# A change to a kernel

A Trainium2 kernel in raw Bass. Each change is traced through the code before it is run; then its result is given, and at the end why.

## The inputs

From the reference program:

~~~python
D_MODEL = 1024
BATCH = 1
SEQ = 256
DEPTH = 1
DA_HEADS = 4
DA_HEAD_DIM = 64
DA_WIDTH = DA_HEADS * 2 * DA_HEAD_DIM
SB_HEADS = 8
SB_HEAD_DIM = 64
SB_WIDTH = SB_HEADS * SB_HEAD_DIM
ROPE_THETA = 10000.0
Q_BLOCK = 128
IN_SIZES = (DA_WIDTH, DA_WIDTH, DA_WIDTH, SB_WIDTH, SB_WIDTH, SB_WIDTH, D_MODEL, D_MODEL)
IN_WIDTH = 3 * DA_WIDTH + 3 * SB_WIDTH + 2 * D_MODEL
N_EXPERTS = 32
TOP_K = 4
D_FF = D_MODEL
SWIGLU_LIMIT = 7.0
SWIGLU_ALPHA = 1.702
MOE_BLOCK = 256
NORM_EPS = 1e-5
kernel_name = "hybrid_diffattn_stickbreak_moe"
_drawn_inputs = setup_inputs
def setup_inputs(seed: int = 0) -> dict:
    key = jax.random.key(seed)
    ks = jax.random.split(key, 24)
    f32 = jnp.float32
    L, D, E, F = DEPTH, D_MODEL, N_EXPERTS, D_FF
    def nrm(k, shape, scale):
        return jax.random.normal(k, shape, f32) * scale
    return {
        "x": nrm(ks[0], (BATCH, SEQ, D), 1.0),
        "norm_mix_g": 1.0 + nrm(ks[1], (L, D), 0.01),
        "w_in": nrm(ks[2], (L, D, IN_WIDTH), D ** -0.5),
        "lambda_q1": nrm(ks[3], (L, DA_HEAD_DIM), 0.1),
        "lambda_k1": nrm(ks[4], (L, DA_HEAD_DIM), 0.1),
        "lambda_q2": nrm(ks[5], (L, DA_HEAD_DIM), 0.1),
        "lambda_k2": nrm(ks[6], (L, DA_HEAD_DIM), 0.1),
        "da_subln_g": 1.0 + nrm(ks[7], (L, 2 * DA_HEAD_DIM), 0.01),
        "w_da_out": nrm(ks[8], (L, DA_WIDTH, D), DA_WIDTH ** -0.5),
        "w_sb_out": nrm(ks[9], (L, SB_WIDTH, D), SB_WIDTH ** -0.5),
        "w_o": nrm(ks[10], (L, D, D), D ** -0.5),
        "norm_ffn_g": 1.0 + nrm(ks[11], (L, D), 0.01),
        "w_router": nrm(ks[12], (L, D, E), D ** -0.5),
        "b_router": nrm(ks[13], (L, E), 0.01),
        "w_gate": nrm(ks[14], (L, E, D, F), D ** -0.5),
        "b_gate": nrm(ks[15], (L, E, F), 0.01),
        "w_up": nrm(ks[16], (L, E, D, F), D ** -0.5),
        "b_up": nrm(ks[17], (L, E, F), 0.01),
        "w_down": nrm(ks[18], (L, E, F, D), F ** -0.5),
        "b_down": nrm(ks[19], (L, E, D), 0.01),
        "norm_final_g": 1.0 + nrm(ks[20], (D,), 0.01),
    }
def setup_inputs(seed=0):
    import zlib
    import numpy as np
    out = dict(_drawn_inputs(seed))
    spreads = {}
    factors = {'lambda_q2': 25.781,
     'da_subln_g': 3.667,
     'b_gate': 21.592,
     'b_up': 31.649,
     'b_down': 51.857,
     'norm_final_g': 200.0,
     'norm_ffn_g': 3.603,
     'b_router': 2.703}
    for name, (base, spread) in spreads.items():
        noise = np.random.default_rng([zlib.crc32(name.encode()), seed]).standard_normal(out[name].shape)
        drawn = base * np.exp(spread * noise) if base else spread * noise
        out[name] = __import__('jax').numpy.asarray(drawn.astype(out[name].dtype))
    for name, factor in factors.items():
        out[name] = (out[name] * factor).astype(out[name].dtype)
    return out
~~~

## The kernel

This version passes the check below. Parts that the changes do not touch are left out, as marked.

~~~python
from contextlib import ExitStack
import numpy as np
import concourse.bass as bass
import concourse.mybir as mybir
from concourse.alu_op_type import AluOpType as ALU
F32 = mybir.dt.float32
BF16 = mybir.dt.bfloat16
I32 = mybir.dt.int32
ACT = mybir.ActivationFunctionType
AX = mybir.AxisListType
P = 128
T = 256
NT = T // P
D = 1024
KC = D // P
# ... lines 16 to 18 left out
W512 = 512
E = 32
FF = 1024
TOP_K = 4
SLOTS = T // 4
ROUNDS = T // SLOTS
PAIRS = E // 2
PAIRS_PER_ITER = 2
ITERS = PAIRS // PAIRS_PER_ITER
SLOTS_AT_ALL = 12
SLOT_COLS = 4096
HEAD_LOADS = 14
LOADS_PER_PAIR = 12
LOADS_PER_ITER = PAIRS_PER_ITER * LOADS_PER_PAIR
# ... lines 33 to 36 left out
FIRST_COLS = T + W512
NEXT = E + 2
BQ = FF // (P // E)
NORM_EPS = 1e-5
# ... lines 41 to 57 left out
    for at in (1, T + 2):
# ... lines 59 to 69 left out
class Steps:
    def __init__(self, engine, semaphore, base=0):
        self.engine, self.semaphore, self.base, self.n = engine, semaphore, base, 0
    def step(self, instruction):
        instruction.then_inc(self.semaphore, 1)
        self.n += 1
    def settle(self):
        self.engine.wait_ge(self.semaphore, self.base + self.n)
QB, KB, VB, QA, KA, VA, GA0, GA1, GB0, GB1 = range(10)
STEP_OF_SLOT = [QB, KB, VB, QA, KA, VA, GA0, GA1, GB0, GB1]
HEAD_SLOT = {1: 1, 2: 2, 3: 3, 4: 4, 5: 5, 6: 6, 7: 7, 8: 1, 9: 2, 10: 3, 11: 5, 12: 4, 13: 6}
# ... lines 81 to 84 left out
    return 2 if n in HEAD_BEFORE else 1
def seven_banks(k):
# ... lines 87 to 93 stand in the diff
UNITS = LOADS_PER_PAIR // 2
START_FILL = 8
ASIDE_LOAD, ASIDE_FROM = 3, 3 * D
# ... lines 97 to 102 stand in the diff
def build(nc, x_d, first_d, lam_q1, lam_k1, lam_q2, lam_k2, subln_g, norm_ffn_g, w_router, b_router, b_gate, b_up,
          b_down4, norm_final_g, head_d, experts_d, const_d, out_d):
    ctx = ExitStack()
    with ctx:
        def sb(name, cols, dt=F32):
            return ctx.enter_context(nc.sbuf_tensor(name, [P, cols], dt))
        def sem(name):
            return ctx.enter_context(nc.semaphore(name))
        ring = sb("ring", SLOTS_AT_ALL * SLOT_COLS)
        def whole(s):
            at = SLOT_OF.index(s)
            return ring[:, at * SLOT_COLS:(at + 1) * SLOT_COLS]
# ... lines 115 to 119 left out
        xT_r = sb("xT", D)
# ... lines 121 to 147 left out
        x3 = x_t[:, :].rearrange("p (a n) -> p a n", a=NT)
        assert SLOT_OF.index(4) == SLOT_OF.index(10) + 1
        first = ring[:, SLOT_OF.index(10) * SLOT_COLS:SLOT_OF.index(10) * SLOT_COLS + KC + KC * FIRST_COLS]
# ... lines 151 to 175 left out
        xT = xT_r[:, :].rearrange("p (c s) -> p c s", c=KC)
        kbT = r_kv[:, 0:1024].rearrange("p (c t) -> p c t", c=4)
        vb3 = r_kv[:, 1024:2048].rearrange("p (a n) -> p a n", a=NT)
        out_w = [slot(HEAD_SLOT[12 + half], KC, W512) for half in range(2)]
        (w11, w12), (w21, w22) = [[out_w[half][:, 4 * k:4 * k + 4, :] for half in range(2)] for k in range(2)]
        w_sum2 = [r[:, :].rearrange("p (c n) -> p c n", c=2) for r in (g_r, xT_r)]
        (m11, m12), (m21, m22) = [[mixT[:, 4 * k:4 * k + 4, a * P:(a + 1) * P] for k in range(2)] for a in range(NT)]
# ... lines 183 to 188 stand in the diff
        bpart = [r[:, lo:lo + BQ].bitcast(BF16).rearrange("p (w n) -> p w n", w=2)
                 for r, lo in ((r_tb, 0), (r_wt, 0), (r_wt, BQ))]
# ... lines 191 to 226 left out
        ssq, table_junk, std, rstd = (small[:, 2 * k:2 * k + 2] for k in range(4))
# ... lines 228 to 235 left out
        nrd = small[:, 104:108]
        eps = small[:, 108:109]
# ... lines 238 to 244 stand in the diff
        sel_r, gs_r, gT_r = sb("sel", NT * P), sb("gs", NT * P), sb("g_T", NT * P)
        s_sel = sel_r[:, :].rearrange("p (a s) -> p a s", a=NT)
# ... lines 247 to 254 left out
        aside_w = aside.rearrange("p (k n) -> p k n", k=2)
# ... lines 256 to 264 left out
        ps = ctx.enter_context(nc.psum_tensor("ps", [P, 8 * W512], F32))
        def bank(b, n=1):
            return ps[:, b * W512:(b + n) * W512]
# ... lines 268 to 271 left out
        Y_B = 4
        slot_loaded = [sem(f"slot_loaded{s}") for s in range(SLOTS_AT_ALL)]
        unit_loaded = [sem(f"unit_loaded{m}") for m in range(UNITS)]
# ... lines 275 to 281 stand in the diff
        w_sums, m_sums, out_read = sem("w_sums"), sem("m_sums"), sem("out_read")
# ... lines 283 to 286 left out
        ld_bd4, ld_gfin, ld_bias, ld_bias3 = sem("ld_bd4"), sem("ld_gfin"), sem("ld_bias"), sem("ld_bias3")
        stored = sem("stored")
# ... lines 289 to 291 left out
        rstd_ready = sem("rstd_ready")
# ... lines 293 to 314 left out
        bias_parts, nr_ready, ssq1_ready, ssq2_ready = (sem(n) for n in (
# ... lines 316 to 328 stand in the diff
            engine.wait_ge(nr_ready, 1)
            rounds = engine.value_load(nr_i[0:1, 0:1], min_val=1, max_val=ROUNDS)
            with engine.If(rounds > 1):
# ... lines 332 to 343 left out
        def _(sp_):
            def load_first():
                for c in range(KC):
                    lo = KC + c * FIRST_COLS if c else 0
                    hi = KC + (c + 1) * FIRST_COLS
                    sp_.dma_start(first[:, lo:hi], first_d[:, lo:hi]).then_inc(ld_first[c], 16)
            def small_loads():
                sp_.dma_start(cst2, const_d[:, C_SEED:C_KEEP]).then_inc(ld_const, 16)
                sp_.dma_start(rope_t, const_d[:, C_ROPE:C_ROPE + 2 * T]).then_inc(ld_const, 16)
                sp_.dma_start(iota, const_d[:, C_IOTA:C_IOTA + SLOTS]).then_inc(ld_const, 16)
# ... lines 354 to 369 left out
            for n in HEAD_ORDER:
# ... lines 371 to 381 left out
                sp_.dma_start(whole(HEAD_SLOT[n]), head_v[n - 1]).then_inc(slot_loaded[HEAD_SLOT[n]], 16)
            def load_half(row, p, first_pair=False):
                m, odd = divmod(p, 2)
                cols = slice(odd * SLOT_COLS, (odd + 1) * SLOT_COLS)
                sp_.dma_start(whole(SLOT_OF[p]), experts_v[row][:, cols]
                              ).then_inc(unit_loaded[m] if odd and not first_pair else slot_loaded[SLOT_OF[p]], 16)
            def load_columns(row, p, lo, hi, loaded):
                at = (p % 2) * SLOT_COLS
                sp_.dma_start(whole(SLOT_OF[p])[:, lo:hi], experts_v[row][:, at + lo:at + hi]).then_inc(loaded, 16)
            def load_unit(row, m):
                sp_.dma_start(unit(m), experts_v[bass.ds(row, 1)].rearrange("k p n -> (k p) n")
                              ).then_inc(unit_loaded[m], 16)
# ... lines 394 to 397 left out
            def load_by_halves(row, p):
                load_columns(row, p, 0, SLOT_COLS // 2, closing_rows[p])
                load_columns(row, p, SLOT_COLS // 2, SLOT_COLS,
                             unit_loaded[p // 2] if p % 2 else slot_loaded[SLOT_OF[p]])
            def load_iteration(i, it, opening=False, closing=False):
                for q in range(PAIRS_PER_ITER):
                    if i is None and q == 0:
                        continue
# ... lines 406 to 417 stand in the diff
                        if n == PAIRS_PER_ITER and m == 0:
                            for p, loaded in enumerate((third_even, unit_loaded[0])):
                                sp_.wait_ge(load_used, n * LOADS_PER_PAIR + p + 1)
                                load_columns(row, p, 0, SLOT_COLS, loaded)
# ... lines 422 to 433 stand in the diff
                                             unit_loaded[m])
                                continue
# ... lines 436 to 441 stand in the diff
                                load_last(row)
                            else:
                                load_half(row, p)
# ... lines 445 to 448 left out
            for p in range(lower):
                sp_.wait_ge(*slot_free[SLOT_OF[p]])
# ... lines 451 to 457 left out
            sp_.wait_ge(*slot_free[HEAD_SLOT[13]])
# ... lines 459 to 463 left out
            sp_.wait_ge(*slot_free[SLOT_OF[LOADS_PER_PAIR - 1]])
# ... lines 465 to 471 left out
            load_iteration(1, 1, opening=True)
            with sp_.Fori(2, ITERS - 1) as i:
                load_iteration(i, i)
            load_iteration(ITERS - 1, ITERS - 1, closing=True)
# ... lines 476 to 487 stand in the diff
            nc.gpsimd.memset(ones, 1.0)
# ... lines 489 to 504 left out
            pool.wait_ge(ld_gfin, 16)
            for a in range(NT):
                pool.wait_ge(y_added, a + 1)
                nc.gpsimd.tensor_tensor(xg[:, a * W512:(a + 1) * W512], x3[:, a, 0:W512], gfin[:, 0:W512],
                                        ALU.mult).then_inc(fin_g, 1)
        @block.scalar
        def _(act):
# ... lines 512 to 617 left out
            nc.scalar.activation(oT[:, 0:2, :], bank(4).rearrange("p (c t) -> p c t", c=2), ACT.Copy,
                                 scale=g_sub8).then_inc(oT_act, 1)
# ... lines 620 to 627 left out
            def router_input(a, b, turn):
                act.wait_ge(tx_done, turn)
# ... lines 630 to 636 left out
            nc.scalar.activation(sq_junk, x3[:, 0, :], ACT.Square, accum_out=ssq[:, 0:1]).then_inc(ssq2_ready, 1)
# ... lines 638 to 641 left out
            nc.scalar.activation(sq_junk[:, 0:W512], x3[:, 1, W512:D], ACT.Square,
                                 accum_out=ssq_half).then_inc(ssq2_ready, 1)
            router_input(1, 1, 3)
            act.wait_ge(ssq2_ready, 2)
            for k, total in enumerate((ssq_third, ssq[:, 1:2])):
                act.wait_ge(x1, 3 + k)
                act.wait_ge(ssq2_ready, 2 + k)
                nc.scalar.activation(sq_junk[:, 0:T], x3[:, 1, k * T:(k + 1) * T], ACT.Square,
                                     accum_out=total).then_inc(ssq2_ready, 1)
            act.wait_ge(ssq2_ready, 4)
            act.wait_ge(bias_ready, 1)
            nc.scalar.activation(std[:, 1:2], ssq[:, 1:2], ACT.Sqrt, scale=1.0 / D, bias=root_bias).then_inc(std2_ready, 1)
# ... lines 654 to 659 stand in the diff
                nc.scalar.activation(table_junk, ones_row, ACT.Sqrt)
            def expert_iteration(i, it, closing=False):
                for q in range(PAIRS_PER_ITER):
                    n = it * PAIRS_PER_ITER + q
                    first, second = pair_bank(q), pair_bank(q + 1)
                    act.wait_ge(g_clipped, n + 1)
                    nc.scalar.activation(sg_s, g_s, ACT.Sigmoid, scale=ALPHA).then_inc(sig_ready, 1)
# ... lines 667 to 669 left out
                    nc.scalar.copy(g_T, bank(first)[:, 0:T]).then_inc(gt_ready, 1)
                    for b in range(2):
                        act.wait_ge(ht_done, n * 2 + b + 1)
                        nc.scalar.copy(hTm[:, 4 * b:4 * b + 4, :],
                                       bank(second + b).rearrange("p (c s) -> p c s", c=4)).then_inc(hT_ready, 1)
                    used = it * LOADS_PER_ITER + LOADS_PER_PAIR * (q + 1)
                    act.wait_ge(load_used, used + LOADS_PER_PAIR - 2)
                    nc.scalar.copy(o_s[:, 0:W512], bank(first)).then_inc(o_ready, 1)
                    if closing and q == PAIRS_PER_ITER - 1:
                        act.wait_ge(load_used, used + LOADS_PER_PAIR - 1)
                        nc.scalar.copy(o_s[:, W512:W512 + W256], bank(first + 1)[:, 0:W256]).then_inc(o_third, 1)
                        act.wait_ge(load_used, used + LOADS_PER_PAIR)
                        nc.scalar.copy(o_s[:, W512 + W256:D], bank(second)[:, 0:W256]).then_inc(o_ready, 1)
                    else:
                        act.wait_ge(load_used, used + LOADS_PER_PAIR)
                        nc.scalar.copy(o_s[:, W512:D], bank(first + 1)).then_inc(o_ready, 1)
            with act.Fori(0, ITERS - 1) as i:
# ... lines 687 to 710 stand in the diff
            for c in range(KC):
# ... lines 712 to 722 left out
            nc.vector.tensor_tensor(sums[0], sums[0], sums[1], ALU.add).then_inc(summed, 1)
# ... lines 724 to 741 left out
            for k in range(2):
                nc.vector.tensor_tensor_reduce(
                    out=r_w[:, 2048 + k * HD:2048 + (k + 1) * HD], in0=lam_in[:, 2 * k * HD:(2 * k + 1) * HD],
                    in1=lam_in[:, (2 * k + 1) * HD:(2 * k + 2) * HD], scale=1.0, scalar=0.0, op0=ALU.mult, op1=ALU.add,
                    accum_out=lam4[:, k:k + 1]).then_inc(lam_dot, 1)
# ... lines 747 to 1185 left out
            def gathered_part(n_value, part, done):
                b, chunks = GATHER_PARTS[part]
                lo, hi = chunks[0], chunks[-1] + 1
# ... lines 1189 to 1195 left out
            for a in range(NT):
                dve.wait_ge(ex_ready, a + 1)
                own.step(nc.vector.tensor_tensor_reduce(out=ex[:, a, :], in0=ex[:, a, :], in1=mask[:, a, :], scale=1.0,
                                                        scalar=0.0, op0=ALU.mult, op1=ALU.add,
                                                        accum_out=rt[:, 6 + a:7 + a]))
# ... lines 1201 to 1221 left out
            def expert_iteration(i, it, closing=False):
                steps = Steps(dve, dve_own, it * DVE_STEPS_PER_ITER + base)
                for q in range(PAIRS_PER_ITER):
                    n = it * PAIRS_PER_ITER + q
                    pair = i * PAIRS_PER_ITER + q
                    first, second = pair_bank(q), pair_bank(q + 1)
                    dve.wait_ge(load_used, it * LOADS_PER_ITER + LOADS_PER_PAIR * (q + 1) + 4)
                    nc.vector.tensor_scalar(g_s, bank(first, 2), LIMIT, None, ALU.min).then_inc(g_clipped, 1)
# ... lines 1230 to 1237 left out
                    dve.wait_ge(sig_ready, n + 1)
                    steps.step(nc.vector.tensor_tensor(g_s, g_s, sg_s, ALU.mult))
# ... lines 1240 to 1249 stand in the diff
                        nc.vector.scalar_tensor_tensor(out=g_s[:, cols], in0=u_s[:, cols], scalar=1.0, in1=g_s[:, cols],
                                                       op0=ALU.add, op1=ALU.mult).then_inc(act_ready, 1)
                    if not (closing and q == PAIRS_PER_ITER - 1):
                        gathered(n + 2, first)
                assert steps.n == DVE_STEPS_PER_ITER
            dve.wait_ge(sc_done, SC_AHEAD)
            with dve.Fori(0, ITERS - 1) as i:
                expert_iteration(i, i)
            expert_iteration(ITERS - 1, ITERS - 1, closing=True)
            def next_round(r):
                nc.vector.tensor_scalar(rkx, rkx, -float(SLOTS), None, ALU.add).then_inc(rank_moved, 1)
                dve.wait_ge(rank_moved, r)
# ... lines 1262 to 1295 stand in the diff
            def wait_slot(n):
                pe.wait_ge(slot_loaded[HEAD_SLOT[n]], 16 * head_turn(n))
# ... lines 1298 to 1607 left out
            def biases(n, which, banks):
                for half in range(2):
                    mm(bank(banks + half), oh[n % 2][0:3 * E, :], bias3[0:3 * E, which, half * W512:(half + 1) * W512],
                       start=True, stop=False, skip_group_check=True)
# ... lines 1612 to 1620 left out
            def start_y():
                pe.wait_ge(gates_T_ready, 1)
                pe.wait_ge(ld_bd4, 16)
                for r in range(4):
# ... lines 1625 to 1632 stand in the diff
                        pe.wait_ge(early_rows, 16)
                    if first_pair and m == ASIDE_LOAD:
                        pe.wait_ge(aside_loaded, 16)
                    if first_pair and s == HEAD_SLOT[12]:
                        pe.wait_ge(early_lower, 16)
                    if last_pair and m in CLOSING_HALVED:
# ... lines 1639 to 1653 stand in the diff
                        if m == ASIDE_LOAD - 1 and q == 1:
# ... lines 1655 to 1683 stand in the diff
                                    gather_second_tokens(3, gat_mid)
                                if m == 2:
                                    gather_first_tokens(4)
# ... lines 1687 to 1704 stand in the diff
                        last = nc.tensor.transpose(bank(first)[:, a * P:(a + 1) * P], gs[:, a, :], ident)
                    last.then_inc(gt_done, 1)
                pe.wait_ge(oh_ready, n + 1)
# ... lines 1708 to 1728 stand in the diff
                        rows = slice(k * SLOTS, (k + 1) * SLOTS)
                        last = mm(out(rows), hTm[:, c, rows], weights[k], start=c == 0, stop=c == KC - 1,
                                  skip_group_check=True)
                    return last
                def scatter(a, lo, hi):
                    half = lo // W512
                    at = half * W512
                    return mm(bank(Y_B + 2 * a + half)[:, lo - at:hi - at], g_T[:, a * P:(a + 1) * P], o_s[:, lo:hi],
                              start=False, stop=True, skip_group_check=True)
                def half_of_columns(half):
                    for m in range(2):
                        w = loaded(8 + 2 * half + m).rearrange("p (c k n) -> p c k n", c=4, k=2)
                        if half == 0:
# ... lines 1742 to 1748 stand in the diff
                                transpose_hidden(1)
                        last.then_inc(load_used, 1)
                def right_columns():
                    loaded(LOADS_PER_PAIR - 2)
# ... lines 1753 to 1756 left out
                    last.then_inc(load_used, 2)
                def closing_quarter(g, bank_of):
                    m = LOADS_PER_PAIR - 2 + g
                    w = loaded(m).rearrange("p (c k n) -> p c k n", c=KC, k=2)
                    for c in range(KC):
# ... lines 1762 to 1771 stand in the diff
                half_of_columns(0)
                if last_pair:
# ... lines 1774 to 1784 stand in the diff
                        half_of_columns(1)
                    else:
                        right_columns()
# ... lines 1788 to 1803 stand in the diff
                gather(pair_bank(1), range(KC))
            rounds_after_first(pe, expert_iteration, resume=gather_again)
def rotary_columns():
    return np.arange(W512).reshape(2, 4, 2, HD // 2).transpose(0, 2, 1, 3).reshape(W512)
# ... lines 1808 to 1812 left out
    for n, step in enumerate(STEP_OF_SLOT):
        c0 = STEP_COLS[step]
        if step in (QA, KA):
# ... lines 1816 to 1820 left out
    for half in range(2):
        out[12 + half] = by_partition(a["w_o"], slice(half * W512, (half + 1) * W512))
    return out[1:].reshape((HEAD_LOADS - 1) * P, SLOT_COLS)
def first_operands(a):
    x_cols = by_partition(a["x"].reshape(T, D)[::-1].T, slice(0, T)).reshape(P, KC, T)
    w_cols = by_partition(a["w_in"], slice(STEP_COLS[QB], STEP_COLS[QB] + W512)).reshape(P, KC, W512)
    gains = a["norm_mix_g"].reshape(KC, P).T
# ... lines 1828 to 1838 stand in the diff
    import concourse.bacc as bacc
# ... lines 1840 to 1867 left out
~~~

## The check

Each version is built for the chip and then run in the instruction-level simulator with its race detector on. The run must end, and the outputs must be finite and agree with the reference within bounds. A version can fail by a data race, a semaphore race, a deadlock, NaN or inf, wrong values, a read of memory that it has not written, or a refusal by the build. The simulator fills memory that was never written with NaN and refuses most reads of bytes that still belong to an earlier tile.

## Change 1, to the kernel above

~~~diff
--- before.py
+++ after.py
@@ -87,7 +87,7 @@
     return 0, 3 if k % 2 else 1, 2
 STEP_COLS = {QA: 0, KA: 512, VA: 1024, QB: 1536, KB: 2048, VB: 2560, GA0: 3072, GA1: 3584, GB0: 4096, GB1: 4608}
 DVE_STEPS_PER_ITER = 6
-SC_PER_PAIR = 4
+SC_PER_PAIR = 6
 SC_AHEAD = SC_PER_PAIR - 1
 SLOT_OF = [7, 1, 8, 0, 2, 9, 3, 5, 10, 4, 6, 11]
 assert sorted(SLOT_OF) == list(range(SLOTS_AT_ALL))
@@ -97,6 +97,8 @@
 HALVED = 5
 W256 = W512 // 2
 CLOSING_HALVED = (7, 8, 9, 10)
+SPLIT_UNITS = (4, 5)
+ACT_LOADS = 2
 SECOND_PAIR_LOADS = [5, 4, 3, 2, 2, 2]
 def unit_count(n, m):
     return (n - 1 + SECOND_PAIR_LOADS[m]) * 16
@@ -183,6 +185,7 @@
         m_sum1 = carve(r_va, 0, W512).rearrange("p (c t) -> p c t", c=4)
         gfin = whole(SLOT_OF[0])[:, 0:D]
         xg = whole(SLOT_OF[0])[:, D:2 * D]
+        fin_products = whole(SLOT_OF[1])[:, W512:2 * W512]
         qaT = r_qa[:, 1024:2048].rearrange("p (c t) -> p c t", c=4)
         sgb = r_qa[:, :].rearrange("p (c t) -> p c t", c=KC)
         braw = r_ob[:, 0:2 * BQ].rearrange("p (w n) -> p w n", w=2)
@@ -238,7 +241,7 @@
         ssq_half, root_bias = small[:, 109:110], small[:, 110:111]
         ssq_third = small[:, 111:112]
         fin_ssq, fin_bias = ossq[:, 0:4], ossq[:, 4:6]
-        fin_junk = whole(SLOT_OF[1])[:, 0:D].bitcast(BF16)
+        fin_junk = whole(SLOT_OF[1])[:, 0:W512].bitcast(BF16)
         nr_i = sb("nr_i", 1, I32)
         gx = sb("gx", NT * E)[:, :].rearrange("p (a n) -> p a n", a=NT)
         rkx = sb("rkx", NT * NEXT)[:, :].rearrange("p (a n) -> p a n", a=NT)
@@ -275,7 +278,8 @@
         third_even = sem("third_even")
         ld_part = [sem(f"ld_part{c}") for c in range(KC)]
         ld_first, closing_rows, last_quarters = ld_part, dict(zip(CLOSING_HALVED, ld_part)), ld_part[4:7]
-        even_right, o_third, stored_left = sem("even_right"), sem("o_third"), sem("stored_left")
+        o_third, stored_left = sem("o_third"), sem("stored_left")
+        fin_left_squared = sem("fin_left_squared")
         load_used = sem("load_used")
         early_rows, first_rows_used = sem("early_rows"), sem("first_rows_used")
         early_lower = sem("early_lower")
@@ -316,13 +320,12 @@
             "bias_parts", "nr_ready", "ssq1_ready", "ssq2_ready"))
         sel_ready, oh_ready, gat_done, xT_ready, gat_first, xT_first = (sem(n) for n in (
             "sel_ready", "oh_ready", "gat_done", "xT_ready", "gat_first", "xT_first"))
-        up_half = sem("up_half")
         g_clipped, gs_ready, gt_done, gt_ready, sig_ready, act_ready = (sem(n) for n in (
             "g_clipped", "gs_ready", "gt_done", "gt_ready", "sig_ready", "act_ready"))
         ht_done, hT_ready, o_ready, sc_done, y_added = (sem(n) for n in (
             "ht_done", "hT_ready", "o_ready", "sc_done", "y_added"))
-        fin_std, fin_done, fin_left, fin_g, fin_bias_ready = (sem(n) for n in (
-            "fin_std", "fin_done", "fin_left", "fin_g", "fin_bias_ready"))
+        fin_std, fin_done, fin_left, fin_g, fin_sums_ready = (sem(n) for n in (
+            "fin_std", "fin_done", "fin_left", "fin_g", "fin_sums_ready"))
         head_v = head_d.rearrange("(u p) n -> u p n", p=P)
         experts_v = experts_d.rearrange("(u p) n -> u p n", p=P)
         def rounds_after_first(engine, body, before=None, resume=None, after=None):
@@ -406,12 +409,7 @@
                     n = it * PAIRS_PER_ITER + q
                     for m in range(UNITS):
                         row = ((0 if i is None else i) * PAIRS_PER_ITER + q) * UNITS + m
-                        if q == 0 and m == UNITS - 1:
-                            for p, loaded in ((2 * m, even_right), (2 * m + 1, unit_loaded[m])):
-                                sp_.wait_ge(load_used, n * LOADS_PER_PAIR + p + 1)
-                                load_columns(row, p, 0, SLOT_COLS, loaded)
-                            continue
-                        if not (closing and q or i is None or (opening and n == PAIRS_PER_ITER and m == 0)):
+                        if not (closing and (q or m in SPLIT_UNITS) or i is None or (opening and n == PAIRS_PER_ITER and m == 0)):
                             sp_.wait_ge(load_used, n * LOADS_PER_PAIR + 2 * m + 2)
                             load_unit(row, m)
                             continue
@@ -422,12 +420,11 @@
                             continue
                         for p in (2 * m, 2 * m + 1):
                             if i is None and p < HALVED:
-                                sp_.wait_ge(first_rows_used, p + 2 if p else 1)
                                 if p == 0:
+                                    sp_.wait_ge(first_rows_used, 1)
                                     load_columns(row, p, 0, D, unit_loaded[m])
-                                    sp_.wait_ge(first_rows_used, 2)
-                                    load_columns(row, p, D, 2 * D, unit_loaded[m])
-                                else:
+                                elif p > ACT_LOADS:
+                                    sp_.wait_ge(first_rows_used, p + 2)
                                     load_columns(row, p, 0, SLOT_COLS // 2, unit_loaded[m])
                                 sp_.wait_ge(load_used, n * LOADS_PER_PAIR + p + 1)
                                 load_columns(row, p, SLOT_COLS // 2, ASIDE_FROM if p == ASIDE_LOAD else SLOT_COLS,
@@ -436,6 +433,8 @@
                             sp_.wait_ge(load_used, n * LOADS_PER_PAIR + p + 1)
                             if i is None:
                                 load_columns(row, p, 0, SLOT_COLS, unit_loaded[m])
+                            elif q == 0:
+                                load_half(row, p)
                             elif p in CLOSING_HALVED:
                                 load_by_halves(row, p)
                             elif p == LOADS_PER_PAIR - 1:
@@ -476,12 +475,11 @@
             rounds = rounds_after_first(sp_, load_iteration)
             sp_.wait_ge(ht_done, rounds * (2 * PAIRS))
             sp_.dma_start(gfin, norm_final_g.partition_broadcast(P)).then_inc(ld_gfin, 16)
-            for k, (a, half) in enumerate(((0, 0), (0, 1), (1, 1))):
-                cols = slice(half * W512, (half + 1) * W512)
-                sp_.wait_ge(fin_done, k + 1)
-                sp_.dma_start(out_d[a * P:(a + 1) * P, cols], x3[:, a, cols]).then_inc(stored, 16)
-            sp_.wait_ge(stored, 16 * 3)
-            sp_.wait_ge(stored_left, 16)
+            for a in range(NT):
+                sp_.wait_ge(fin_done, a + 1)
+                sp_.dma_start(out_d[a * P:(a + 1) * P, W512:D], x3[:, a, W512:D]).then_inc(stored, 16)
+            sp_.wait_ge(stored, 16 * NT)
+            sp_.wait_ge(stored_left, 16 * NT)
         @block.gpsimd
         def _(pool):
             nc.gpsimd.memset(eps, NORM_EPS)
@@ -654,6 +652,12 @@
             for a in range(NT):
                 act.wait_ge(neg_top, a + 1)
                 nc.scalar.activation(ex[:, a, :], lg[:, a, 0:E], ACT.Exp, bias=rt[:, 4 + a:5 + a]).then_inc(ex_ready, 1)
+            for p in range(ACT_LOADS + 1):
+                lo, hi = (0, SLOT_COLS // 2) if p else (D, 2 * D)
+                at = (p % 2) * SLOT_COLS
+                act.wait_ge(first_rows_used, p + 2)
+                act.dma_start(whole(SLOT_OF[p])[:, lo:hi], experts_v[UNITS + p // 2][:, at + lo:at + hi]
+                              ).then_inc(unit_loaded[p // 2], 16)
             act.wait_ge(g4_done, 1)
             nc.scalar.copy(gates_T, bank(5)[:, 0:P]).then_inc(gates_T_ready, 1)
             def load_root_table():
@@ -687,24 +691,22 @@
                 expert_iteration(i, i)
             expert_iteration(ITERS - 1, ITERS - 1, closing=True)
             rounds_after_first(act, expert_iteration, after=load_root_table)
-            def final_squares(a, half):
-                act.wait_ge(y_added, 2 * half + a + 1)
-                nc.scalar.activation(fin_junk[:, (2 * a + half) * W512:(2 * a + half + 1) * W512],
-                                     x3[:, a, half * W512:(half + 1) * W512], ACT.Square,
-                                     accum_out=fin_ssq[:, 2 * a + half:2 * a + half + 1]).then_inc(ssq1_ready, 1)
+            act.wait_ge(y_added, 2 * NT + 1)
+            nc.scalar.activation(fin_junk[:, 0:W512], x3[:, 0, W512:D], ACT.Square,
+                                 accum_out=fin_ssq[:, 2:3]).then_inc(ssq1_ready, 1)
             for a in range(NT):
-                final_squares(a, 0)
+                if a == 0:
+                    act.wait_ge(ssq1_ready, 1)
+                act.wait_ge(fin_sums_ready, a + 1)
+                nc.scalar.activation(std[:, a:a + 1], fin_ssq[:, 2 + a:3 + a], ACT.Sqrt, scale=1.0 / D,
+                                     bias=fin_bias[:, a:a + 1]).then_inc(fin_std, 1)
             for a in range(NT):
-                final_squares(a, 1)
-                act.wait_ge(ssq1_ready, 3 + a)
-                act.wait_ge(fin_bias_ready, a + 1)
-                nc.scalar.activation(std[:, a:a + 1], fin_ssq[:, 2 * a + 1:2 * a + 2], ACT.Sqrt, scale=1.0 / D,
-                                     bias=fin_bias[:, a:a + 1]).then_inc(fin_std, 1)
-            act.wait_ge(rstd_ready, 2)
-            act.wait_ge(fin_g, 2)
-            nc.scalar.activation(x3[:, 1, 0:W512], xg[:, W512:D], ACT.Copy, scale=rstd[:, 1:2]).then_inc(fin_left, 1)
-            act.wait_ge(fin_left, 1)
-            act.dma_start(out_d[P:2 * P, 0:W512], x3[:, 1, 0:W512]).then_inc(stored_left, 16)
+                act.wait_ge(rstd_ready, a + 1)
+                act.wait_ge(fin_g, a + 1)
+                nc.scalar.activation(x3[:, a, 0:W512], xg[:, a * W512:(a + 1) * W512], ACT.Copy,
+                                     scale=rstd[:, a:a + 1]).then_inc(fin_left, 1)
+                act.wait_ge(fin_left, a + 1)
+                act.dma_start(out_d[a * P:(a + 1) * P, 0:W512], x3[:, a, 0:W512]).then_inc(stored_left, 16)
         @block.vector
         def _(dve):
             own = Steps(dve, dve_own)
@@ -1240,10 +1242,7 @@
                     steps.settle()
                     for half in range(2):
                         cols = slice(half * W512, (half + 1) * W512)
-                        if half == 0:
-                            dve.wait_ge(up_half, n + 1)
-                        else:
-                            dve.wait_ge(load_used, it * LOADS_PER_ITER + LOADS_PER_PAIR * (q + 1) + 8)
+                        dve.wait_ge(load_used, it * LOADS_PER_ITER + LOADS_PER_PAIR * (q + 1) + 6 + 2 * half)
                         steps.step(nc.vector.tensor_scalar(u_s[:, cols], bank(second + half), LIMIT, -LIMIT, ALU.min,
                                                            ALU.max))
                         steps.settle()
@@ -1262,34 +1261,40 @@
                 nc.vector.tensor_scalar(rt[:, 12:13], rkx[:, 0, 0:1], 0.0, None, ALU.mult)
             rounds = rounds_after_first(dve, expert_iteration, next_round,
                                         resume=lambda: gathered(PAIRS + 1, pair_bank(1)))
-            def add_experts(half):
+            def add_experts(k, a, lo, hi):
+                half = lo // W512
+                at = half * W512
+                dve.wait_ge(sc_done, rounds * (SC_PER_PAIR * PAIRS) + k)
+                nc.vector.tensor_tensor(x3[:, a, lo:hi], bank(Y_B + 2 * a + half)[:, lo - at:hi - at], x3[:, a, lo:hi],
+                                        ALU.add).then_inc(y_added, 1)
+            def final_squares(a, half):
                 cols = slice(half * W512, (half + 1) * W512)
-                for a in range(NT):
-                    dve.wait_ge(sc_done, rounds * (SC_PER_PAIR * PAIRS) + 2 * half + a)
-                    nc.vector.tensor_tensor(x3[:, a, cols], bank(Y_B + 2 * a + half), x3[:, a, cols],
-                                            ALU.add).then_inc(y_added, 1)
-            def half_bias(a):
-                dve.wait_ge(ssq1_ready, a + 1)
-                nc.vector.tensor_scalar(fin_bias[:, a:a + 1], fin_ssq[:, 2 * a:2 * a + 1], 1.0 / D, NORM_EPS, ALU.mult,
-                                        ALU.add).then_inc(fin_bias_ready, 1)
-            def final_root(a):
+                return nc.vector.tensor_tensor_reduce(
+                    out=fin_products, in0=x3[:, a, cols], in1=x3[:, a, cols], scale=1.0, scalar=0.0, op0=ALU.mult,
+                    op1=ALU.add, accum_out=fin_ssq[:, 2 * half + a:2 * half + a + 1])
+            final = Steps(dve, fin_left_squared)
+            for a in range(NT):
+                add_experts(a, a, 0, W512)
+            for a in range(NT):
+                dve.wait_ge(y_added, a + 1)
+                final.settle()
+                final.step(final_squares(a, 0))
+            final.settle()
+            nc.vector.tensor_scalar(fin_bias, fin_ssq[:, 0:2], 1.0 / D, NORM_EPS, ALU.mult,
+                                    ALU.add).then_inc(fin_sums_ready, 1)
+            for a in range(NT):
+                add_experts(2 + a, a, W512, W512 + W256)
+            for a in range(NT):
+                add_experts(4 + a, a, W512 + W256, D)
+            dve.wait_ge(y_added, 3 * NT)
+            final_squares(1, 1).then_inc(fin_sums_ready, 1)
+            dve.wait_ge(ld_gfin, 16)
+            for a in range(NT):
                 dve.wait_ge(fin_std, a + 1)
                 nc.vector.reciprocal(rstd[:, a:a + 1], std[:, a:a + 1]).then_inc(rstd_ready, 1)
                 dve.wait_ge(rstd_ready, a + 1)
-            def scaled_right(a):
                 nc.vector.scalar_tensor_tensor(out=x3[:, a, W512:D], in0=x3[:, a, W512:D], scalar=rstd[:, a:a + 1],
                                                in1=gfin[:, W512:D], op0=ALU.mult, op1=ALU.mult).then_inc(fin_done, 1)
-            add_experts(0)
-            for a in range(NT):
-                half_bias(a)
-            add_experts(1)
-            dve.wait_ge(ld_gfin, 16)
-            final_root(0)
-            dve.wait_ge(fin_g, 1)
-            nc.vector.tensor_scalar(x3[:, 0, 0:W512], xg[:, 0:W512], rstd[:, 0:1], None, ALU.mult).then_inc(fin_done, 1)
-            scaled_right(0)
-            final_root(1)
-            scaled_right(1)
         @block.tensor
         def _(pe):
             mm = nc.tensor.matmul
@@ -1625,8 +1630,15 @@
                     rows = slice(r * E, (r + 1) * E)
                     last = mm(bank(Y_B + r), gates_T[rows, :], bd4[rows, :], start=True, stop=True)
                 last.then_inc(sc_done, SC_AHEAD)
-            def expert_pair(n, q, first_pair=False, last_pair=False):
+            def expert_pair(n, q, first_pair=False, before_last=False, last_pair=False):
                 first, second = pair_bank(q), pair_bank(q + 1)
+                def whole_loaded(m):
+                    s = SLOT_OF[m]
+                    if first_pair or m % 2 == 0:
+                        turn = 1 if first_pair else 3 if last_pair and m // 2 in SPLIT_UNITS else 2
+                        pe.wait_ge(slot_loaded[s], (list(HEAD_SLOT.values()).count(s) + turn) * 16)
+                    else:
+                        pe.wait_ge(unit_loaded[m // 2], unit_count(n, m // 2))
                 def loaded(m):
                     s = SLOT_OF[m]
                     if first_pair and m == LOADS_PER_PAIR - 1:
@@ -1639,15 +1651,8 @@
                         pe.wait_ge(closing_rows[m], 32)
                     elif last_pair and m == LOADS_PER_PAIR - 1:
                         pe.wait_ge(last_quarters[0], 32)
-                    elif first_pair or last_pair:
-                        if first_pair or m % 2 == 0:
-                            pe.wait_ge(slot_loaded[s], (list(HEAD_SLOT.values()).count(s) + (1 if first_pair else 2)) * 16)
-                        else:
-                            pe.wait_ge(unit_loaded[m // 2], unit_count(n, m // 2))
-                    elif q == 0 and m == LOADS_PER_PAIR - 2:
-                        pe.wait_ge(even_right, n * 8)
-                    elif q == 0 and m == LOADS_PER_PAIR - 1:
-                        pe.wait_ge(unit_loaded[m // 2], unit_count(n, m // 2))
+                    elif first_pair or last_pair or before_last and m // 2 in SPLIT_UNITS:
+                        whole_loaded(m)
                     elif m % 2 == 0:
                         if m == 0 and q == 0:
                             pe.wait_ge(third_even, 16)
@@ -1655,29 +1660,19 @@
                             pe.wait_ge(aside_next, 16)
                         pe.wait_ge(unit_loaded[m // 2], unit_count(n, m // 2))
                     return whole(s)
-                def second_half_loaded(m):
-                    s = SLOT_OF[m]
-                    if m % 2:
-                        pe.wait_ge(unit_loaded[m // 2], unit_count(n, m // 2))
-                    else:
-                        pe.wait_ge(slot_loaded[s], (list(HEAD_SLOT.values()).count(s) + 2) * 16)
-                def gate_or_up(which, banks):
-                    if which == 1 or not first_pair:
-                        biases(q, which, banks)
+                def gate(banks):
+                    if not first_pair:
+                        biases(q, 0, banks)
                     for m in range(4):
-                        w = loaded(4 * which + m).rearrange("p (c h k n) -> p c h k n", c=2, h=2, k=2)
-                        if which == 0 and m == 3 and first_pair:
+                        w = loaded(m).rearrange("p (c h k n) -> p c h k n", c=2, h=2, k=2)
+                        if m == 3 and first_pair:
                             spread_gates()
-                        if which == 0 and first_pair:
+                        if first_pair:
                             pe.wait_ge(*((xT_first, 1), (xT_ready, 1), (xT_mid, 1), (xT_ready, 2))[m])
-                        elif which == 0 and m % 2 == 0:
+                        elif m % 2 == 0:
                             pe.wait_ge(xT_ready, n * 2 + 1 + m // 2)
-                        by_half = which == 1 and m == 3
-                        for c, half in (((0, 0), (1, 0), (0, 1), (1, 1)) if by_half and not last_pair else
-                                        ((0, 0), (0, 1), (1, 0), (1, 1))):
-                            if last_pair and by_half and (c, half) == (1, 0):
-                                second_half_loaded(4 * which + m)
-                            if first_pair and which == 0 and (c, half) == (1, 0):
+                        for c, half in ((0, 0), (0, 1), (1, 0), (1, 1)):
+                            if first_pair and (c, half) == (1, 0):
                                 if m == 0:
                                     pe.wait_ge(xT_first, 2)
                                 if m == 1:
@@ -1687,18 +1682,31 @@
                                     gather_second_tokens(4, gat_done)
                             for k in range(2):
                                 rows = slice(k * SLOTS, (k + 1) * SLOTS)
-                                weights = aside_w if first_pair and 4 * which + m == ASIDE_LOAD and c == half == 1 else w[:, c, half]
-                                last = mm(bank(banks + half)[rows, :], xT[:, 2 * m + c, rows],
-                                          weights[:, k], start=False,
+                                weights = aside_w if first_pair and m == ASIDE_LOAD and c == half == 1 else w[:, c, half]
+                                last = mm(bank(banks + half)[rows, :], xT[:, 2 * m + c, rows], weights[:, k], start=False,
                                           stop=m == 3 and c == 1, skip_group_check=True)
-                            if by_half and (c, half) == (1, 0):
-                                last.then_inc(up_half, 1)
-                            if first_pair and (4 * which + m < HALVED and (c, half) == (0, 1) or
-                                               4 * which + m == 0 and (c, half) == (0, 0)):
+                            if first_pair and ((c, half) == (0, 1) or m == 0 and (c, half) == (0, 0)):
                                 last.then_inc(first_rows_used, 1)
                         last.then_inc(load_used, 1)
-                        if which == 1 and m == 1:
+                def up(banks):
+                    biases(q, 1, banks)
+                    for m in range(4):
+                        half = m // 2
+                        w = loaded(4 + m).rearrange("p (c k n) -> p c k n", c=4, k=2)
+                        for c in range(4):
+                            if last_pair and 4 + m in CLOSING_HALVED and c == 2:
+                                whole_loaded(4 + m)
+                            for k in range(2):
+                                rows = slice(k * SLOTS, (k + 1) * SLOTS)
+                                last = mm(bank(banks + half)[rows, :], xT[:, 4 * (m % 2) + c, rows], w[:, c, k],
+                                          start=False, stop=m % 2 == 1 and c == 3, skip_group_check=True)
+                            if first_pair and 4 + m < HALVED and c == 1:
+                                last.then_inc(first_rows_used, 1)
+                        last.then_inc(load_used, 1)
+                        if m == 1:
                             transpose_gates()
+                        if m == 2:
+                            transpose_hidden(0)
                 def transpose_gates():
                     pe.wait_ge(gs_ready, n + 1)
                     for a in range(NT):
@@ -1708,21 +1716,19 @@
                 def gather_next():
                     pe.wait_ge(sel_ready, n + 2)
                     gather(first, range(KC))
-                gate_or_up(0, first)
-                if first_pair:
-                    start_y()
-                gate_or_up(1, second)
-                pe.wait_ge(gt_ready, n + 1)
-                if q == 1 and not last_pair:
-                    gather_next()
                 def transpose_hidden(b):
                     pe.wait_ge(act_ready, n * 2 + b + 1)
                     for c in range(4 * b, 4 * b + 4):
                         last = nc.tensor.transpose(bank(second + b)[:, (c % 4) * P:(c % 4 + 1) * P],
                                                    g_s[:, c * P:(c + 1) * P], ident)
                     last.then_inc(ht_done, 1)
-                transpose_hidden(0)
+                gate(first)
+                if first_pair:
+                    start_y()
+                up(second)
+                pe.wait_ge(gt_ready, n + 1)
                 if q == 1 and not last_pair:
+                    gather_next()
                     pe.wait_ge(xT_ready, n * 2 + 4)
                 def down(weights, out, c):
                     for k in range(2):
@@ -1742,7 +1748,7 @@
                             pe.wait_ge(hT_ready, n * 2 + m + 1)
                         for c in range(4):
                             if last_pair and c == 2:
-                                second_half_loaded(8 + 2 * half + m)
+                                whole_loaded(8 + 2 * half + m)
                             last = down([w[:, c, k, :] for k in range(2)], lambda rows: bank(first + half)[rows, :],
                                         4 * m + c)
                             if half == m == 0 and c == 1:
@@ -1762,10 +1768,12 @@
                         if g == 0 and c == KC // 2:
                             pe.wait_ge(o_ready, n * 2 + 1)
                             scatter(0, 0, W512).then_inc(sc_done, 1)
-                            second_half_loaded(m)
+                            whole_loaded(m)
                         if g == 1 and c in (2, 4):
                             pe.wait_ge(last_quarters[c // 2], 32)
                         if g == 1 and c == 6:
+                            pe.wait_ge(o_third, 1)
+                            scatter(0, W512, W512 + W256).then_inc(sc_done, 1)
                             pe.wait_ge(unit_loaded[UNITS - 1], unit_count(n, UNITS - 1))
                         last = down([w[:, c, k, :] for k in range(2)], lambda rows: bank(bank_of)[rows, 0:W256], c)
                     last.then_inc(load_used, 1)
@@ -1774,11 +1782,10 @@
                     closing_quarter(0, first + 1)
                     scatter(1, 0, W512).then_inc(sc_done, 1)
                     closing_quarter(1, second)
-                    pe.wait_ge(o_third, 1)
-                    for a in range(NT):
-                        scatter(a, W512, W512 + W256)
+                    scatter(1, W512, W512 + W256).then_inc(sc_done, 1)
                     pe.wait_ge(o_ready, n * 2 + 2)
                     for a in range(NT):
+                        pe.wait_ge(y_added, NT + a + 1)
                         scatter(a, W512 + W256, D).then_inc(sc_done, 1)
                 else:
                     if q == 0:
@@ -1788,16 +1795,19 @@
                     for half in range(2):
                         pe.wait_ge(o_ready, n * 2 + half + 1)
                         for a in range(NT):
-                            scatter(a, half * W512, (half + 1) * W512).then_inc(sc_done, 1)
+                            last = scatter(a, half * W512, (half + 1) * W512)
+                    last.then_inc(sc_done, SC_PER_PAIR)
                 if q == 0:
                     gather_next()
             def expert_iteration(i, it):
                 for q in range(PAIRS_PER_ITER):
                     expert_pair(it * PAIRS_PER_ITER + q, q)
             expert_pair(0, 0, first_pair=True)
-            with pe.Fori(0, ITERS - 1) as i:
+            with pe.Fori(0, ITERS - 2) as i:
                 expert_pair(i * PAIRS_PER_ITER + 1, 1)
                 expert_pair(i * PAIRS_PER_ITER + 2, 0)
+            expert_pair(PAIRS - 3, 1)
+            expert_pair(PAIRS - 2, 0, before_last=True)
             expert_pair(PAIRS - 1, 1, last_pair=True)
             def gather_again():
                 pe.wait_ge(sel_ready, PAIRS + 1)
@@ -1828,11 +1838,11 @@
     return np.concatenate([gains, np.concatenate([x_cols, w_cols], 2).reshape(P, KC * FIRST_COLS)], 1)
 def expert_weights(a):
     out = np.empty((PAIRS, 3, 2, P, 4, 2, 2, W512), np.float32)
-    for w, name in enumerate(("w_gate", "w_up")):
-        out[:, w] = a[name].reshape(PAIRS, 2, 2, 4, P, 2, W512).transpose(0, 2, 4, 3, 5, 1, 6)
-    down = a["w_down"].reshape(PAIRS, 2, KC, P, 2, W512).transpose(0, 4, 3, 2, 1, 5)
-    out[:, 2] = down.reshape(out[:, 2].shape)
-    right = down[1::2, 1].reshape(PAIRS // 2, P, KC, 2, 2, W256).transpose(0, 1, 4, 2, 3, 5)
+    out[:, 0] = a["w_gate"].reshape(PAIRS, 2, 2, 4, P, 2, W512).transpose(0, 2, 4, 3, 5, 1, 6)
+    for w, name in ((1, "w_up"), (2, "w_down")):
+        columns = a[name].reshape(PAIRS, 2, KC, P, 2, W512).transpose(0, 4, 3, 2, 1, 5)
+        out[:, w] = columns.reshape(out[:, w].shape)
+    right = columns[1::2, 1].reshape(PAIRS // 2, P, KC, 2, 2, W256).transpose(0, 1, 4, 2, 3, 5)
     out[1::2, 2, 1] = right.reshape(out[1::2, 2, 1].shape)
     return out.reshape(PAIRS * UNITS * P, 2 * SLOT_COLS)
 def kernel(**inputs):
~~~

### Trace

1. Hunks, in order.
 - `SC_PER_PAIR` 4→6, so `SC_AHEAD` 3→5. `SPLIT_UNITS = (4, 5)` and `ACT_LOADS = 2` are new.
 - `fin_products` takes SLOT_OF[1] columns 512:1024, and `fin_junk` shrinks to columns 0:512.
 - Semaphores `even_right`, `up_half` and `fin_bias_ready` go; `fin_left_squared` and `fin_sums_ready` come.
 - SP loses the right-hand even split, loads units 4 and 5 of pair 14 by halves, and leaves three partial loads to ACT.
 - Final stores are divided between SP and ACT.
 - ACT gets three DMAs for pair 1 and a new final chain.
 - DVE waits on `load_used` for both up halves, and its ending uses column thirds.
 - PE splits gate from up, transposes hidden half 0 inside `up`, moves `sc_done` increments, adds `y_added` waits and peels pairs 13 and 14.
 - The host lays `w_up` out by output-column half.

2. Up layout. The host makes [pair, half, P, KC, k, n]. Load 4+m holds half `m // 2`, chunks `4 * (m % 2)` to +3. PE reads `(c k n)` with c=4 and `xT[:, 4 * (m % 2) + c, rows]`. m=0 gives half 0, chunks 0-3; m=3 gives half 1, chunks 4-7. Both sides agree.

3. `first_rows_used` in pair 0: load 0 gives 1 and 2, loads 1, 2, 3 give 3, 4, 5, and up load 4 gives 6 after c=1. ACT waits 2, 3, 4 for p=0, 1, 2; SP waits 1 for p=0 and 5, 6 for p=3, 4. Each overwritten range has been read: 0:1024 or 1024:2048 of load 0, and 0:2048 of the others.
 `unit_loaded[0]` for pair 1 gets five loads (80), three from SP and two from ACT. Unit 1 gets four and unit 2 three. These match `SECOND_PAIR_LOADS`; PE waits for the full sum.

4. Can ACT's new waits block PE? ACT needs `first_rows_used` 4, reached in gate load 2. The next ACT product, `gates_T`, follows `g4_done`, and `spread_gates()` is called at m=3. In the printed lines the gather selections come from DVE, so no cycle appears.

5. Pair 14. SP's closing iteration makes load 8 raise `slot_loaded[10]` and load 9 raise `unit_loaded[4]`; 10 and 11 do likewise. `before_last` waits turn 2 for evens and `unit_count(14, 4)` = 15×16 for odds: two loads for pair 1, then pairs 2 to 14, total 15.
 In pair 15 the split evens are at turn 3, after pairs 0, 14 and 15. Loads 0, 2, 4, 6 stay at turn 2. Load 7's second half goes to `unit_loaded[3]`, which `whole_loaded(7)` waits. Counts fit.
 PE's Fori runs i=0..5, pairs 1..12; then come 13, 14, 15.

6. Early `transpose_hidden(0)`: it waits `act_ready` 2n+1. DVE's half 0 waits `12(n+1) + 6`, reached after up load 5, so PE has passed that increment. The transpose writes bank `second`, already read by DVE, while later up work writes `second + 1`. ACT's `g_T` copy needs `gt_done`, issued at m=1, before `ht_done`. No cycle.

7. Ending with one round. `start_y` gives `sc_done` 5, and fifteen pairs add 90: 95. Pair 15 raises 96, 97 (left), 98 (a=0, 512:768), 99 (a=1), 100, 101. DVE waits 96+k, k=0..5.
 Does the 768:1024 scatter collide with DVE reading the same bank at 512:768? Two engines on one bank and quadrant collide even at disjoint columns, as the Trainium skill's PSUM page states. `y_added` 3 closes a=0 (bank 5) and 4 closes a=1 (bank 7).

8. Final sums. `final.settle()` separates the first two uses of `fin_products` and precedes the bias; the third use follows it. ACT squares x3[:,0,512:1024] after `y_added` 5; DVE squares the a=1 half after 6. `fin_sums_ready` is 1 for the biases and 2 for column 3. ACT's self-wait `ssq1_ready` 1 orders column 2. SLOT_OF[1] was consumed at gate load 1 of pair 15, ordered by `sc_done`.
 ACT writes left x3 only after `fin_g` and `rstd_ready`, behind Pool's and DVE's reads.

9. What if `rounds` is 2? PE runs `expert_pair(PAIRS - 1, 1, last_pair=True)` unconditionally, before `rounds_after_first(pe, expert_iteration, resume=gather_again)`. In it PE needs `y_added` 3.
 DVE raises `y_added` only in `add_experts`, after its own `rounds_after_first` returns. It first runs `next_round` and `gathered(PAIRS + 1, pair_bank(1))`, whose data come from PE's `gather_again`, behind the blocked wait. Then `add_experts` needs `sc_done` 192+k, while PE stands at 99. The old closing code had no `y_added` wait. With two or more rounds this is a cycle: PE waits for DVE's final add, and DVE waits for PE's second round.
 Part of `rounds_after_first` is left out, but its `engine.If(rounds > 1)` and both call positions are printed.

10. Does this input reach a second round? A round takes `SLOTS` = 64 tokens per expert; the mean is 256×4/32 = 32. Independent routing has spread about 5.3, so 64 would be rare.
 But `da_subln_g` is scaled by 3.667. After the 0.8 factor, attention features have size about 2.9; sigmoid gates leave about 1.5 against a residual of size 1. Causal averages share directions between tokens. A shared part near 0.1 of the router input variance moves the most favoured of 32 experts by about 0.6 sigma against a cut of 1.15, giving roughly 0.3 of the tokens, about 75.
 The sharing depends on the drawn lambda: a negative value increases it, one near 1 nearly removes it. A count above 64 is therefore plausible, not proved.

11. Later-round loads, for completeness: pair 16 expects `unit_count(16, 4)` = 17×16, and SP's `load_unit` supplies the seventeenth. The counting supports later rounds; the `y_added` wait does not.

12. Weighing. With one round every printed count and bank order closes, the riskiest access being the last scatter, closed by `pe.wait_ge(y_added, NT + a + 1)`. With more rounds that line stops PE for ever. The skewed routing estimate favours more than one round slightly, so the forecast is a hang, with real uncertainty because the round count depends on data.

Verdict before the run: it deadlocks (chance of passing: 45 in 100).

### Result

The version passed the check. It also gave the right result on a Trainium2 chip.

## Why change 1 passed

A near version failed with a data race:

~~~text
PsumBankConflict: PSUM bank conflict (core 0): PE WRITE(ps) and the earlier DVE READ(ps) both use PSUM bank 5, partitions 0-31, and nothing orders them: the earlier instruction is DVE instruction #609 and engine PE is only synchronized with DVE instructions through #601.
Prior Instruction I-2111 : DVE TensorTensor wait:S[sc_done]>=R[DVE_tmp_2108] out=[dt.float32@x_set+512:[[2048, 128], [1, 256]]] in=[dt.float32@ps_set+2560:[[4096, 128], [1, 256]], dt.float32@x_set+512:[[2048, 128], [1, 256]]] op=AluOpType.add  update:S[y_added]++1
[cut]
~~~

From that version to this one:

~~~diff
--- before.py
+++ after.py
@@ -1786,4 +1786,5 @@
                     pe.wait_ge(o_ready, n * 2 + 2)
                     for a in range(NT):
+                        pe.wait_ge(y_added, NT + a + 1)
                         scatter(a, W512 + W256, D).then_inc(sc_done, 1)
                 else:
~~~

The risky place is Y bank 5 in the closing pair. PE's `scatter(0, W512, W512 + W256).then_inc(sc_done, 1)` brings `sc_done` to 98 (5 from `start_y`, 90 from fifteen pairs, then the third closing increment). `add_experts(2, 0, W512, W512 + W256)` waits for 98 and reads columns 0 to 255 of bank 5. PE later writes columns 256 to 511 of that bank with `scatter(a, W512 + W256, D)`, a=0.

The columns are disjoint, but the PSUM skill page puts the conflict at bank × quadrant. The near version's message names exactly this: DVE's read at `ps_set+2560` (5 × 512), 256 wide, against PE's write to bank 5.

The one differing line, `pe.wait_ge(y_added, NT + a + 1)`, orders it. DVE's adds raise `y_added` to 1 and 2 for the left halves, 3 for bank 5 and 4 for bank 7, and PE waits for 3 and 4. Bank 7 would likely have conflicted likewise; the message does not name it.

The wait closes no cycle in a single round: those DVE adds need only `sc_done` 98 and 99, which PE raises before waiting. The final adds wait for 100 and 101. The chip also gave the right result.

The trace in hindsight. The forecast was wrong. Step 7 had the deciding bank rule and its guard right. Step 10 went wrong: "about 75" tokens for one expert rested on an assumed shared variance of 0.1 and an unknown lambda. The only firm figures were 64 slots against a mean of 32. Step 12 then let that estimate outweigh the closed single-round path. The printed code could not give the round count; it required "plausible, not proved" to stay a side condition, not a hang on this input.

Step 9's order is real in the printed lines: PE waits for `y_added` in the closing code, while DVE calls `add_experts` only after `rounds = rounds_after_first(dve, ...)`. With more than one round a hang is likely. The passing version has that order too; no run shown establishes a second round, so it counts as not run. The remaining counts recheck: 95 before the closing pair, 96 to 101 in it.

To carry over. When a PSUM bank's result is drained in column pieces, check that each later matmul into the bank waits for the earlier piece's read, since the conflict is per bank and quadrant. When such a wait sits before an optional data-dependent round, keep the hang it may cause there apart from the forecast for the given input unless the input is shown to take that round.
